# Layer-0 mixers: new schedule places for the look-ahead B-side projection (hidden-state load, weight loads, matmuls, evacuation) of the later tiles

A Trainium2 kernel in raw Bass, reviewed for correctness before it was run.

## The reference

~~~python
import math
import jax, jax.numpy as jnp
from jax import lax
import numpy as np
D_MODEL = 1024
BATCH = 1
SEQ = 2048
DEPTH = 2
DEC_BATCH = 8
DEC_SEQ = 4
PAST_LEN = 2048
PAGE_SIZE = 128
N_AB = (DEPTH + 1) // 2
N_C = DEPTH // 2
EPS = 1e-6
NEG_INF = -1e30
CHUNK = 64
A_HEADS = 8
A_KV_HEADS = 2
A_HEAD_DIM = 64
A_ROPE_DIM = A_HEAD_DIM // 4
ROPE_THETA = 500000.0
IDX_HEADS = 4
IDX_DIM = 64
IDX_ROPE_DIM = IDX_DIM // 4
TOPK_MAX = 256
Q_BLOCK = 128
A_WIDTH = A_HEADS * A_HEAD_DIM
A_KV_WIDTH = A_KV_HEADS * A_HEAD_DIM
IDX_Q_WIDTH = IDX_HEADS * IDX_DIM
B_HEADS = 4
B_QK_DIM = 64
B_V_DIM = 128
B_QK_WIDTH = B_HEADS * B_QK_DIM
B_WIDTH = B_HEADS * B_V_DIM
RET_THETA = 10000.0
C_QK_HEADS = 4
C_V_HEADS = 8
C_QK_DIM = 128
C_V_DIM = 128
C_QK_WIDTH = C_QK_HEADS * C_QK_DIM
C_WIDTH = C_V_HEADS * C_V_DIM
CONV_W = 4
C_CONV_DIM = 2 * C_QK_WIDTH + C_WIDTH
AB_SIZES = (A_WIDTH, A_KV_WIDTH, A_KV_WIDTH, IDX_Q_WIDTH, IDX_DIM, IDX_HEADS, A_WIDTH,
            B_QK_WIDTH, B_QK_WIDTH, B_WIDTH, B_WIDTH)
AB_IN = sum(AB_SIZES)
AB_OUT = A_WIDTH + B_WIDTH
C_SIZES = (C_CONV_DIM, C_WIDTH, C_V_HEADS, C_V_HEADS)
C_IN = sum(C_SIZES)
kernel_name = 'hybrid_dsa_retention_gdn_step'
F32 = jnp.float32
def _split(x, sizes):
    cuts = [int(c) for c in np.cumsum(sizes)[:-1]]
    return jnp.split(x, cuts, axis=-1)
def rmsnorm(x, g):
    xf = x.astype(F32)
    y = xf * lax.rsqrt(jnp.mean(xf * xf, axis=-1, keepdims=True) + EPS)
    return (y * g.astype(F32)).astype(x.dtype)
def l2norm(x):
    xf = x.astype(F32)
    return xf * lax.rsqrt(jnp.sum(xf * xf, axis=-1, keepdims=True) + EPS)
def rope(x, pos, rot_dim, theta):
    half = rot_dim // 2
    inv = 1.0 / (theta ** (jnp.arange(half, dtype=F32) / half))
    ang = pos.astype(F32)[:, None] * inv
    cos = jnp.cos(ang)[:, None, :]
    sin = jnp.sin(ang)[:, None, :]
    xr = x[..., :rot_dim].astype(F32)
    x1, x2 = xr[..., :half], xr[..., half:]
    rot = jnp.concatenate([x1 * cos - x2 * sin, x2 * cos + x1 * sin], axis=-1)
    return jnp.concatenate([rot.astype(x.dtype), x[..., rot_dim:]], axis=-1)
def gather_rows(x, idx):
    return jax.vmap(lambda xb, ib: xb[ib])(x, idx)
def index_scores(iq, ik, iw):
    s = jnp.einsum('bthd,bsd->bths', iq.astype(F32), ik.astype(F32)) * IDX_DIM ** -0.5
    return jnp.einsum('bths,bth->bts', jax.nn.relu(s), iw.astype(F32))
def sparse_attend(q, kg, vg, ok):
    Bn, T = q.shape[:2]
    qg = q.reshape(Bn, T, A_KV_HEADS, A_HEADS // A_KV_HEADS, A_HEAD_DIM).astype(F32)
    s = jnp.einsum('btgrd,btkgd->btgrk', qg, kg.astype(F32)) * A_HEAD_DIM ** -0.5
    s = jnp.where(ok[:, :, None, None, :], s, NEG_INF)
    p = jax.nn.softmax(s, axis=-1)
    o = jnp.einsum('btgrk,btkgd->btgrd', p, vg.astype(F32))
    return o.reshape(Bn, T, A_HEADS, A_HEAD_DIM).astype(q.dtype)
def dsa_prompt(q, k, v, iq, ik, iw, topk):
    Bn, S_ = q.shape[:2]
    nb = S_ // Q_BLOCK
    def to_blocks(t):
        return jnp.moveaxis(t.reshape((Bn, nb, Q_BLOCK) + t.shape[2:]), 1, 0)
    key_pos = jnp.arange(S_)
    def one_block(args):
        qb, iqb, iwb, t0 = args
        tpos = t0 + jnp.arange(Q_BLOCK)
        vis = key_pos[None, None, :] <= tpos[None, :, None]
        sc = jnp.where(vis, index_scores(iqb, ik, iwb), -jnp.inf)
        _, sel = lax.top_k(sc, topk)
        ok = sel <= tpos[None, :, None]
        return sparse_attend(qb, gather_rows(k, sel), gather_rows(v, sel), ok)
    out = lax.map(one_block, (to_blocks(q), to_blocks(iq), to_blocks(iw), jnp.arange(nb) * Q_BLOCK))
    return jnp.moveaxis(out, 0, 1).reshape(q.shape)
def dsa_sample(q, k_new, v_new, iq, ik_new, iw, cache_k, cache_v, cache_kidx, page_table, topk):
    DBn, T = q.shape[:2]
    past = page_table.shape[1] * PAGE_SIZE
    ik_past = cache_kidx[page_table].reshape(DBn, past, IDX_DIM)
    ik_all = jnp.concatenate([ik_past.astype(ik_new.dtype), ik_new], axis=1)
    tpos = past + jnp.arange(T)
    key_pos = jnp.arange(past + T)
    vis = key_pos[None, None, :] <= tpos[None, :, None]
    sc = jnp.where(vis, index_scores(iq, ik_all, iw), -jnp.inf)
    _, sel = lax.top_k(sc, topk)
    ok = sel <= tpos[None, :, None]
    in_past = sel < past
    lp = jnp.minimum(sel, past - 1)
    phys_page = jnp.take_along_axis(page_table, (lp // PAGE_SIZE).reshape(DBn, -1), axis=1).reshape(sel.shape)
    rows = phys_page * PAGE_SIZE + lp % PAGE_SIZE
    kp = cache_k.reshape((-1,) + cache_k.shape[2:])[rows]
    vp = cache_v.reshape((-1,) + cache_v.shape[2:])[rows]
    ln = jnp.clip(sel - past, 0, T - 1)
    kg = jnp.where(in_past[..., None, None], kp.astype(k_new.dtype), gather_rows(k_new, ln))
    vg = jnp.where(in_past[..., None, None], vp.astype(v_new.dtype), gather_rows(v_new, ln))
    return sparse_attend(q, kg, vg, ok)
def _to_chunks(t, nc, C):
    t = t.reshape((t.shape[0], nc, C) + t.shape[2:])
    return jnp.moveaxis(t, 2, 3)
def _from_chunks(o):
    Bn, nc, H, C, D = o.shape
    return jnp.moveaxis(o, 3, 2).reshape(Bn, nc * C, H, D)
def retention_chunked(q, k, v, state):
    Bn, S_, H = q.shape[:3]
    C = math.gcd(S_, CHUNK)
    nc = S_ // C
    log_g = jnp.log(1.0 - 2.0 ** (-5.0 - jnp.arange(H, dtype=F32)))
    q, k, v = (_to_chunks(t.astype(F32), nc, C) for t in (q, k, v))
    idx = jnp.arange(C, dtype=F32)
    diff = idx[:, None] - idx[None, :]
    dmask = jnp.where(diff >= 0, jnp.exp(diff[None] * log_g[:, None, None]), 0.0)
    q_dec = jnp.exp((idx + 1.0)[None, :] * log_g[:, None])
    k_dec = jnp.exp((C - 1.0 - idx)[None, :] * log_g[:, None])
    chunk_dec = jnp.exp(C * log_g)
    att = jnp.einsum('bnhid,bnhjd->bnhij', q, k) * dmask
    intra = jnp.einsum('bnhij,bnhje->bnhie', att, v)
    kv = jnp.einsum('bnhjd,hj,bnhje->bnhde', k, k_dec, v)
    def step(r, kv_n):
        return chunk_dec[None, :, None, None] * r + kv_n, r
    r_fin, r_prev = lax.scan(step, state.astype(F32), jnp.moveaxis(kv, 1, 0))
    r_prev = jnp.moveaxis(r_prev, 0, 1)
    cross = jnp.einsum('bnhid,hi,bnhde->bnhie', q, q_dec, r_prev)
    return _from_chunks(intra + cross), r_fin
def gated_delta_chunked(q, k, v, g, beta, state):
    Bn, S_, H, Dk = q.shape
    Dv = v.shape[-1]
    C = math.gcd(S_, CHUNK)
    nc = S_ // C
    q, k, v = (_to_chunks(t.astype(F32), nc, C) for t in (q, k, v))
    g = _to_chunks(g.astype(F32), nc, C)
    beta = _to_chunks(beta.astype(F32), nc, C)
    gc = jnp.cumsum(g, axis=-1)
    idx = jnp.arange(C)
    tri = idx[:, None] >= idx[None, :]
    strict = idx[:, None] > idx[None, :]
    decay = jnp.exp(jnp.where(tri, gc[..., :, None] - gc[..., None, :], -jnp.inf))
    kb = k * beta[..., None]
    m = jnp.where(strict, jnp.einsum('bnhid,bnhjd->bnhij', kb, k) * decay, 0.0)
    rhs = jnp.concatenate([v * beta[..., None], kb * jnp.exp(gc)[..., None]], axis=-1)
    sol = lax.linalg.triangular_solve(m + jnp.eye(C, dtype=F32), rhs, left_side=True,
                                      lower=True, unit_diagonal=True)
    u, w = sol[..., :Dv], sol[..., Dv:]
    qk = jnp.where(tri, jnp.einsum('bnhid,bnhjd->bnhij', q, k) * decay, 0.0)
    qd = q * jnp.exp(gc)[..., None]
    kt = k * jnp.exp(gc[..., -1:] - gc)[..., None]
    gl = jnp.exp(gc[..., -1])
    def step(s, xs):
        u_n, w_n, qk_n, qd_n, kt_n, gl_n = xs
        v_new = u_n - jnp.einsum('bhcd,bhde->bhce', w_n, s)
        o = jnp.einsum('bhcd,bhde->bhce', qd_n, s) + jnp.einsum('bhij,bhje->bhie', qk_n, v_new)
        s = s * gl_n[..., None, None] + jnp.einsum('bhcd,bhce->bhde', kt_n, v_new)
        return s, o
    xs = tuple(jnp.moveaxis(t, 1, 0) for t in (u, w, qk, qd, kt, gl))
    s_fin, o = lax.scan(step, state.astype(F32), xs)
    return _from_chunks(jnp.moveaxis(o, 0, 1)), s_fin
def causal_conv(x, prefix, w):
    T = x.shape[1]
    xp = jnp.concatenate([prefix.astype(x.dtype), x], axis=1)
    y = sum(xp[:, j:j + T] * w[j] for j in range(CONV_W))
    return jax.nn.silu(y), xp[:, T:]
def ab_project(h, pos, w_in):
    Bn, T, _ = h.shape
    qa, ka, va, iq, ik, iw, za, qb, kb, vb, zb = _split(h @ w_in, AB_SIZES)
    qa = rope(qa.reshape(Bn, T, A_HEADS, A_HEAD_DIM), pos, A_ROPE_DIM, ROPE_THETA)
    ka = rope(ka.reshape(Bn, T, A_KV_HEADS, A_HEAD_DIM), pos, A_ROPE_DIM, ROPE_THETA)
    va = va.reshape(Bn, T, A_KV_HEADS, A_HEAD_DIM)
    iq = rope(iq.reshape(Bn, T, IDX_HEADS, IDX_DIM), pos, IDX_ROPE_DIM, ROPE_THETA)
    ik = rope(ik.reshape(Bn, T, 1, IDX_DIM), pos, IDX_ROPE_DIM, ROPE_THETA)[:, :, 0]
    iw = iw * IDX_HEADS ** -0.5
    qb = rope(qb.reshape(Bn, T, B_HEADS, B_QK_DIM), pos, B_QK_DIM, RET_THETA)
    kb = rope(kb.reshape(Bn, T, B_HEADS, B_QK_DIM), pos, B_QK_DIM, RET_THETA) * B_QK_DIM ** -0.5
    vb = vb.reshape(Bn, T, B_HEADS, B_V_DIM)
    return qa, ka, va, iq, ik, iw, za, qb, kb, vb, zb
def ab_output(oa, za, ob, zb, gn_gain, w_out):
    Bn, T = oa.shape[:2]
    obf = ob.astype(F32)
    mu = jnp.mean(obf, axis=-1, keepdims=True)
    var = jnp.mean(jnp.square(obf - mu), axis=-1, keepdims=True)
    obn = (obf - mu) * lax.rsqrt(var + EPS) * gn_gain.astype(F32).reshape(B_HEADS, B_V_DIM)
    ya = oa.reshape(Bn, T, A_WIDTH) * jax.nn.silu(za)
    yb = (obn.reshape(Bn, T, B_WIDTH) * jax.nn.silu(zb.astype(F32))).astype(za.dtype)
    return jnp.concatenate([ya, yb], axis=-1) @ w_out
def c_mixer(h, w_in, conv_w, a_log, dt_bias, gdn_norm, w_out, conv_prefix, state):
    Bn, T, _ = h.shape
    qkv, z, a, b = _split(h @ w_in, C_SIZES)
    qkv, conv_new = causal_conv(qkv, conv_prefix, conv_w)
    q, k, v = _split(qkv, (C_QK_WIDTH, C_QK_WIDTH, C_WIDTH))
    rep = C_V_HEADS // C_QK_HEADS
    q = jnp.repeat(l2norm(q.reshape(Bn, T, C_QK_HEADS, C_QK_DIM)) * C_QK_DIM ** -0.5, rep, axis=2)
    k = jnp.repeat(l2norm(k.reshape(Bn, T, C_QK_HEADS, C_QK_DIM)), rep, axis=2)
    v = v.reshape(Bn, T, C_V_HEADS, C_V_DIM)
    g = -jnp.exp(a_log.astype(F32)) * jax.nn.softplus(a.astype(F32) + dt_bias.astype(F32))
    beta = jax.nn.sigmoid(b.astype(F32))
    o, s_new = gated_delta_chunked(q, k, v, g, beta, state)
    o = rmsnorm(o, gdn_norm) * jax.nn.silu(z.reshape(Bn, T, C_V_HEADS, C_V_DIM).astype(F32))
    y = o.reshape(Bn, T, C_WIDTH).astype(h.dtype) @ w_out
    return y, s_new, conv_new
def setup_inputs(seed: int = 0) -> dict:
    key = jax.random.key(seed)
    ks = iter(jax.random.split(key, 24))
    def nrm(shape, scale):
        return scale * jax.random.normal(next(ks), shape, F32)
    n_pages = PAST_LEN // PAGE_SIZE
    n_pool = (DEC_BATCH * n_pages * 5) // 4
    page_table = jax.random.permutation(next(ks), n_pool)[:DEC_BATCH * n_pages]
    page_table = page_table.reshape(DEC_BATCH, n_pages).astype(jnp.int32)
    a_log = jnp.log(jax.random.uniform(next(ks), (N_C, C_V_HEADS), F32, 1.0, 16.0))
    dt = jnp.exp(jax.random.uniform(next(ks), (N_C, C_V_HEADS), F32, math.log(1e-3), math.log(1e-1)))
    dt_bias = dt + jnp.log(-jnp.expm1(-dt))
    return {
        'x_prompt': nrm((BATCH, SEQ, D_MODEL), 1.0),
        'x_sample': nrm((DEC_BATCH, DEC_SEQ, D_MODEL), 1.0),
        'cache_k': nrm((N_AB, n_pool, PAGE_SIZE, A_KV_HEADS, A_HEAD_DIM), 1.0),
        'cache_v': nrm((N_AB, n_pool, PAGE_SIZE, A_KV_HEADS, A_HEAD_DIM), 1.0),
        'cache_kidx': nrm((N_AB, n_pool, PAGE_SIZE, IDX_DIM), 1.0),
        'state_ret': nrm((N_AB, DEC_BATCH, B_HEADS, B_QK_DIM, B_V_DIM), 0.3),
        'state_gdn': nrm((N_C, DEC_BATCH, C_V_HEADS, C_QK_DIM, C_V_DIM), 0.1),
        'state_conv': nrm((N_C, DEC_BATCH, CONV_W - 1, C_CONV_DIM), 1.0),
        'page_table': page_table,
        'norm_w': 1.0 + nrm((DEPTH, D_MODEL), 0.02),
        'w_in_ab': nrm((N_AB, D_MODEL, AB_IN), D_MODEL ** -0.5),
        'w_out_ab': nrm((N_AB, AB_OUT, D_MODEL), AB_OUT ** -0.5),
        'gn_ret': 1.0 + nrm((N_AB, B_WIDTH), 0.02),
        'w_in_c': nrm((N_C, D_MODEL, C_IN), D_MODEL ** -0.5),
        'conv_w': nrm((N_C, CONV_W, C_CONV_DIM), CONV_W ** -0.5),
        'a_log': a_log,
        'dt_bias': dt_bias,
        'gdn_norm': 1.0 + nrm((N_C, C_V_DIM), 0.02),
        'w_out_c': nrm((N_C, C_WIDTH, D_MODEL), C_WIDTH ** -0.5),
        'final_norm': 1.0 + nrm((D_MODEL,), 0.02),
    }
def reference(x_prompt, x_sample, cache_k, cache_v, cache_kidx, state_ret, state_gdn, state_conv,
              page_table, norm_w, w_in_ab, w_out_ab, gn_ret, w_in_c, conv_w, a_log, dt_bias,
              gdn_norm, w_out_c, final_norm):
    Bp, Tp = x_prompt.shape[:2]
    Ts = x_sample.shape[1]
    past = page_table.shape[1] * PAGE_SIZE
    pos_p = jnp.arange(Tp)
    pos_s = past + jnp.arange(Ts)
    topk_p = min(TOPK_MAX, Tp // 4)
    topk_s = min(TOPK_MAX, (past + Ts) // 4)
    yp, ys = x_prompt, x_sample
    kp_l, vp_l, ip_l, ks_l, vs_l, is_l = [], [], [], [], [], []
    rp_l, rs_l, gp_l, gs_l, cp_l, cs_l = [], [], [], [], [], []
    for layer in range(DEPTH):
        j = layer // 2
        if layer % 2 == 0:
            qa, ka, va, iq, ik, iw, za, qb, kb, vb, zb = ab_project(rmsnorm(yp, norm_w[layer]), pos_p, w_in_ab[j])
            oa = dsa_prompt(qa, ka, va, iq, ik, iw, topk_p)
            ob, r_new = retention_chunked(qb, kb, vb, jnp.zeros((Bp, B_HEADS, B_QK_DIM, B_V_DIM), F32))
            yp = yp + ab_output(oa, za, ob, zb, gn_ret[j], w_out_ab[j])
            kp_l.append(ka); vp_l.append(va); ip_l.append(ik); rp_l.append(r_new)
            qa, ka, va, iq, ik, iw, za, qb, kb, vb, zb = ab_project(rmsnorm(ys, norm_w[layer]), pos_s, w_in_ab[j])
            oa = dsa_sample(qa, ka, va, iq, ik, iw, cache_k[j], cache_v[j], cache_kidx[j], page_table, topk_s)
            ob, r_new = retention_chunked(qb, kb, vb, state_ret[j])
            ys = ys + ab_output(oa, za, ob, zb, gn_ret[j], w_out_ab[j])
            ks_l.append(ka); vs_l.append(va); is_l.append(ik); rs_l.append(r_new)
        else:
            zero_conv = jnp.zeros((Bp, CONV_W - 1, C_CONV_DIM), yp.dtype)
            zero_s = jnp.zeros((Bp, C_V_HEADS, C_QK_DIM, C_V_DIM), F32)
            dy, s_new, c_new = c_mixer(rmsnorm(yp, norm_w[layer]), w_in_c[j], conv_w[j], a_log[j], dt_bias[j],
                                       gdn_norm[j], w_out_c[j], zero_conv, zero_s)
            yp = yp + dy
            gp_l.append(s_new); cp_l.append(c_new)
            dy, s_new, c_new = c_mixer(rmsnorm(ys, norm_w[layer]), w_in_c[j], conv_w[j], a_log[j], dt_bias[j],
                                       gdn_norm[j], w_out_c[j], state_conv[j], state_gdn[j])
            ys = ys + dy
            gs_l.append(s_new); cs_l.append(c_new)
    y_prompt = rmsnorm(yp, final_norm)
    y_sample = rmsnorm(ys, final_norm)
    return (y_prompt, y_sample,
            jnp.stack(kp_l), jnp.stack(vp_l), jnp.stack(ip_l),
            jnp.stack(ks_l), jnp.stack(vs_l), jnp.stack(is_l),
            jnp.stack(rp_l), jnp.stack(rs_l),
            jnp.stack(gp_l), jnp.stack(gs_l),
            jnp.stack(cp_l), jnp.stack(cs_l))
_drawn_inputs = setup_inputs
def setup_inputs(seed=0):
    import zlib
    import numpy as np
    out = dict(_drawn_inputs(seed))
    spreads = {}
    factors = {'gn_ret': 5.357,
     'gdn_norm': 21.254,
     'final_norm': 8.0,
     'cache_k': 3.282,
     'cache_kidx': 2.733}
    for name, (base, spread) in spreads.items():
        noise = np.random.default_rng([zlib.crc32(name.encode()), seed]).standard_normal(out[name].shape)
        drawn = base * np.exp(spread * noise) if base else spread * noise
        out[name] = __import__('jax').numpy.asarray(drawn.astype(out[name].dtype))
    for name, factor in factors.items():
        out[name] = (out[name] * factor).astype(out[name].dtype)
    return out
~~~

## The kernel before

This version passed the check below.

Parts that the change does not touch are left out, as marked.

~~~python
import concourse.bass as bass
from concourse import mybir
from contextlib import ExitStack
import numpy as np
FP = mybir.dt.float32
BF = mybir.dt.bfloat16
I32 = mybir.dt.int32
ALU = mybir.AluOpType
ACT = mybir.ActivationFunctionType
AX = mybir.AxisListType.X
ds = bass.ds
P = 128
D = 1024
KD = D // P
SEQ, DB, DT = 2048, 8, 4
NT = SEQ // P
ROWS = (NT + 1) * P
SR = DB * DT
PAST, PAGE = 2048, 128
NPG = PAST // PAGE
HB = DB // 2
TOPK = 256
EPS = 1e-6
BIG = 1e30
FAR = 2.0 ** 100
AH, HD = 8, 64
RH, RV = 4, 128
ABW = 3140
C_QA, C_KA, C_VA, C_IQ, C_IK, C_IW, C_ZA = 0, 512, 640, 768, 1024, 1088, 1092
C_QB, C_KB, C_VB, C_ZB = 1604, 1860, 2116, 2628
A_CUTS = [(0, 512), (512, 1024), (1024, 1092)]
B_CUTS = [(1092, 1604), (1604, 2116), (2116, 2628), (2628, 3140)]
AW, NA, NB = 1092, len(A_CUTS), len(B_CUTS)
CUTS = A_CUTS + B_CUTS
LAG = 4
NHEADS17 = 17
GROUPS = 4
GT = NT // GROUPS
CH = 512
STEPS = 24
SKEYS = PAST + DT
SCH = PAST // CH + 1
CC, CIN = 2048, 3088
def units_before(g):
    return sum(GT * (k + 1) for k in range(g))
def constants():
# ... lines 47 to 49 left out
    pos = np.concatenate([np.arange(SEQ), np.tile(PAST + np.arange(DT), DB), np.zeros(ROWS - SEQ - SR)]).astype(f)
# ... lines 51 to 54 left out
    cc = np.tile(np.concatenate([c, c], 1)[:, None], (1, NHEADS17, 1))
    ss = np.tile(np.concatenate([-s, s], 1)[:, None], (1, NHEADS17, 1))
# ... lines 57 to 75 left out
    out["cdec"] = np.tile(np.exp(P * lg), (P, 1)).astype(f)
# ... lines 77 to 79 left out
    out["kside"] = np.tile((np.arange(NT) + 1.0) * P - 2 * TOPK + 0.5, (P, 1)).astype(f)
    out["cdec2"] = np.exp(P * lg)[2 * np.arange(2)[None] + (p[:, None] >= HD)].astype(f)
    out["pow2"] = np.tile(2.0 ** -(1.0 + np.arange(STEPS + 1)), (P, 1)).astype(f)
    return out
START = 1
# ... lines 85 to 104 left out
def layer0_project(nc, io, S):
    ctx = ExitStack()
    with ctx:
        def sb(name, shape, dt=FP):
            return ctx.enter_context(nc.sbuf_tensor(name, shape, dt))
# ... lines 110 to 119 left out
        PT = [ctx.enter_context(nc.psum_tensor("P0T%d" % k, [P, 512], FP)) for k in range(2)]
        PA = [ctx.enter_context(nc.psum_tensor("P0A%d" % k, [P, 512], FP)) for k in range(6)]
# ... lines 122 to 156 left out
            rows(0)
            rows(1)
            sp.dma_start(ptab[:, :], io["page_table"]).then_inc(S["ptab0_loaded"], 16)
            sp.dma_start(ident[:, :], io["ident"]).then_inc(S["c0_loaded"], 16)
            sp.dma_start(nw0[:, :], io["norm_w"][0:1, :].rearrange("a (c p) -> p (a c)", p=P),
                         allow_slow_non_contiguous=True).then_inc(S["c0_loaded"], 16)
            for n, (a, b) in enumerate(A_CUTS):
                if n == 2:
                    rows(2)
                for c in range(KD):
                    sp.dma_start(w_all[:, c, a:b], io["w_in_ab"][c * P:(c + 1) * P, a:b]).then_inc(S["w0_loaded%d" % n], 16)
            sp.wait_ge(S["ptab0_loaded"], after(16))
            for t in range(NT + 1):
                if 3 <= t + 2 <= NT:
                    rows(t + 2)
                if t < len(eighths):
                    index_pages(sp, *eighths[t])
                sp.wait_ge(S["hT_sb"], after(2 * t + 2))
                sp.dma_start(io["hT_all"][t * P:(t + 1) * P, :], hT[:, t % 3, :, :].rearrange("p c t -> p (c t)"))\
                  .then_inc(S["hT_stored%d" % (t % 3)], 16)
                store(t)
            sp.wait_ge(S["idx_kept"], after(16 * DB * NPG))
            sp.wait_ge(S["late_values"], 16 * DB * NPG)
            sp.wait_ge(S["value_kept"], after(16 * DB * NPG))
            for k in range(2):
                sp.wait_ge(S["pr_stored%d" % k], after(16 * len(range(k, NT + 1, 2))))
            for k in range(3):
                sp.wait_ge(S["hT_stored%d" % k], after(16 * len(range(k, NT + 1, 3))))
        @block.scalar
        def _(act):
            def norm(t):
                act.wait_ge(S["x0_loaded%d" % (t % 3)], after(16 * (t // 3 + 1)))
                act.wait_ge(S["rstd0_ready"], after(max(t - 1, 0)))
                act.wait_ge(S["x0_scaled"], after(t))
                act.activation(junk[:, :], x[:, t % 3, :], ACT.Square, accum_out=ssum[:, t % 2:t % 2 + 1])\
                   .then_inc(S["ss0_ready"], 1)
                act.wait_ge(S["rstd0_ready"], after(t + 1))
                act.wait_ge(S["ss0_ready"], after(t + 1))
                act.activation(x[:, t % 3, :], x[:, t % 3, :], ACT.Copy, scale=rstd[:, t % 2:t % 2 + 1])\
                   .then_inc(S["x0_scaled"], 1)
            def evacuate(t):
                act.wait_ge(S["pr_stored%d" % (t % 2)], after(16 * (t // 2)))
                for n, (a, b) in enumerate(A_CUTS):
                    u = NA * t + n
                    act.wait_ge(S["m_ps"], after(u + 1))
                    act.copy(pr[:, t % 2, a:b], PA[u % 6][:, 0:b - a]).then_inc(S["m_evac"], 1)
            act.wait_ge(S["c0_loaded"], after(32))
            norm(0)
            norm(1)
            act.wait_ge(S["ptab0_loaded"], after(16))
            quarters = [(b, part, first) for part in range(2) for b in range(DB) for first in (0, 4)]
            for t in range(NT + 1):
                if t + 2 <= NT:
                    norm(t + 2)
                evacuate(t)
                for q in quarters[2 * t:2 * t + 2]:
                    value_pages(act, *q)
        @block.vector
        def _(dve):
            dve.wait_ge(S["c0_loaded"], after(32))
            for t in range(NT + 1):
                if t >= 3:
                    dve.wait_ge(S["m_ps"], after(NA * (t - 2)))
                    dve.wait_ge(S["hT_stored%d" % (t % 3)], after(16 * (t // 3)))
                for u in range(2):
                    dve.wait_ge(S["xT_ps"], after(2 * t + u + 1))
                    dve.tensor_tensor(hT[:, t % 3, 4 * u:4 * u + 4, :],
                                      PT[u][:, :].rearrange("p (c t) -> p c t", t=P),
                                      nw0[:, 4 * u:4 * u + 4].unsqueeze(2).to_broadcast([P, 4, P]), ALU.mult)\
                       .then_inc(S["hT_sb"], 1)
        @block.tensor
        def _(pe):
            def turn(t):
                pe.wait_ge(S["x0_scaled"], after(t + 1))
                pe.wait_ge(S["hT_sb"], after(2 * t))
                for u in range(2):
                    for k in range(4):
                        c = 4 * u + k
                        ins = pe.transpose(PT[u][:, k * P:(k + 1) * P], x[:, t % 3, c * P:(c + 1) * P], ident[:, :])
                    ins.then_inc(S["xT_ps"], 1)
            def project(t):
                pe.wait_ge(S["hT_sb"], after(2 * t + 2))
                for n, (a, b) in enumerate(A_CUTS):
                    u = NA * t + n
                    if t == 0:
                        pe.wait_ge(S["w0_loaded%d" % n], after(16 * KD))
                    pe.wait_ge(S["m_evac"], after(max(u - 5, 0)))
                    for c in range(KD):
                        ins = pe.matmul(PA[u % 6][:, 0:b - a], hT[:, t % 3, c, :], w_all[:, c, a:b],
                                        start=(c == 0), stop=(c == KD - 1))
                    ins.then_inc(S["m_ps"], 1)
            pe.wait_ge(S["c0_loaded"], after(32))
            turn(0)
            for t in range(NT + 1):
                if t + 1 <= NT:
                    turn(t + 1)
                project(t)
        @block.gpsimd
        def _(pool):
            link, fresh = link_in(pool, S["pool_link"])
            pool.memset(nhalf[:, :], -0.5).then_inc(S["n0_ready"], 1)
            pool.wait_ge(S["n0_ready"], after(1))
            pool.wait_ge(S["ptab0_loaded"], after(16))
            for t in range(NT + 1):
                s = t % 2
                pool.wait_ge(S["ss0_ready"], after(t + 1))
                pool.wait_ge(S["x0_scaled"], after(max(t - 1, 0)))
                link(pool.tensor_scalar(rstd[:, s:s + 1], ssum[:, s:s + 1], 1.0 / D, EPS, ALU.mult, ALU.add))
                pool.tensor_tensor(rstd[:, s:s + 1], rstd[:, s:s + 1], nhalf[:, 0:1], ALU.pow)\
                    .then_inc(S["rstd0_ready"], 1)
                if t < len(eighths):
                    key_pages(pool, *eighths[t])
B_TURN = (1, 2, 0, 3)
FILL = 4
TWO_H = 6
def widths(t):
    return [min(CH, (t + 1) * P - c) for c in range(0, (t + 1) * P, CH)]
def mixers_order():
    steps = []
    def add(place, engine, name, *which):
        steps.append((place, engine, name, which))
    for n in range(-4, NT):
        b = 100.0 * n
        f = n + 3
        if 0 <= f < NT:
            add(b - (83 if f else 101), "sp", "load", f)
            add(b + 4 if f < 4 else b - 26, "pool", "rope", f)
            add(b + 8, "sp", "keep", f)
            add(b + 9, "pool", "values", f)
            add(b + 10, "pool", "kdecay", f)
            add(b + 10, "pe", "turn_q", f)
            add(b + 11, "pe", "turn_k", f)
            add(b + 12, "act", "copy_q", f)
            add(b + 12.5, "pe", "turn_b", f)
            add(b + 13, "act", "copy_k", f)
            add(b + 14, "act", "copy_b", f)
            add(b + 16, "act", "tanh", f)
            add(b + 17, "pool", "qdecay", f)
            add(b + 18, "pe", "ret_scores", f)
            add(b + 18.5, "pe", "ret_state", f)
            add(b + 20, "dve", "ret_mask", f)
            add(b + 22, "dve", "gates", f)
            add(b + 23, "pe", "ret_out", f)
            add(b + 25, "dve", "ret_update", f)
            add(b + 25.5, "act", "ret_copy", f)
            add(b + 29, "dve", "gn_mean", f)
            add(b + 31, "pool", "gn_centre", f)
            add(b + 37, "dve", "gn_square", f)
            add(b + 39, "pool", "gn_gate", f)
            add(b + 42, "sp", "store_yb", f)
            if f >= 2:
                units = [(c, j) for c in range(len(widths(f))) for j in range(2)]
                for k, (c, j) in enumerate(units):
                    p = b + 30 + 50.0 * k / len(units)
                    add(p, "pe", "index", f, c, j)
                    add(p + 2, "act", "relu", f, c, j)
                    add(p + 4, "dve", "weigh", f, c, j)
                add(b + 88, "dve", "bounds", f)
        g = n + 4
        if g <= NT:
            add(b - (60 if g <= TWO_H else 5), "sp", "load_h", g)
            for k in range(16):
                add(b + 8 + 5.5 * k, "pe", "project", g, k // 4, k % 4)
                add(b + 8 + 5.5 * k - 21, "sp", "load_w", g, k // 4, k % 4)
            for k in range(4):
                add(b + 8 + 5.5 * (4 * k + 3) + 1, "act", "keep_b", g, k)
        if g == NT:
            add(b + 100, "sp", "store_b", g)
        s = n + 2
        if 2 <= s < NT:
            for k in range(STEPS // 2):
                search_step(add, b + 5 + 7.0 * k, s, k)
        s = n + 1
        if 2 <= s < NT:
            for k in range(STEPS // 2, STEPS):
                search_step(add, b + 3 + 6.0 * (k - STEPS // 2), s, k)
            add(b + 80.5, "dve", "rank", s)
            add(b + 81.5, "pool", "over_mask", s)
            add(b + 81.8, "dve", "mask", s)
        elif 0 <= s < 2:
            add(b + 76, "pool", "causal", s)
        t = n
        if t >= 0:
            k = len(widths(t))
            for r in range(4):
                q = b + 20.0 * r
                for c in range(k):
                    add(q + 20.0 * c / k, "pe", "scores", t, r, c)
                    add(q + 20.0 * (c + 0.7) / k, "dve", "masked", t, r, c)
                add(q + 20, "dve", "maxima", t, r)
                add(q + 21, "act", "exp", t, r)
                d = 8.0 / k
                for c in range(k):
                    for a in range(2):
                        p = q + 23 + d * (2 * c + a)
                        add(p, "pe", "turn_p", t, r, a, c)
                        add(p + 0.3, "act", "copy_p", t, r, a, c)
                    add(p + 1.2 * d + 0.4, "pe", "times_v", t, r, c)
            add(b + 84, "dve", "inverse", t)
            add(b + 86, "pool", "gate_a", t)
            add(b + 101.5, "act", "copy_o", t)
            add(b + 102.2, "pe", "turn_o", t)
            add(b + 103, "dve", "out_a", t)
            add(b + 104, "sp", "store_ya", t)
    sample_steps(add)
    steps.sort(key=lambda s: s[0])
    order, nth, count = {}, {}, {}
    for _, engine, name, which in steps:
        order.setdefault(engine, []).append((name, which))
        count[name] = count.get(name, 0) + 1
        nth[(name,) + which] = count[name]
    return order, nth
def sample_steps(add):
    add(-380, "sp", "s_load")
    add(-317, "pool", "s_rope")
    add(-316.5, "pool", "s_select")
    add(-316, "pe", "s_turn")
    add(-315, "dve", "s_spread")
    for c in range(SCH):
        p = -310 + 22.0 * c
        if c < SCH - 1:
            add(p - 9, "sp", "s_stage", c)
            for i in range(HB):
                add(p + 3 * i, "pe", "s_blocks", c, i)
                add(p + 3 * i + 1, ("act", "dve")[i % 2], "s_copy", c, i)
        add(p + 12, "pe", "s_index", c)
        add(p + 13, "act", "s_relu", c)
        add(p + 16, "pe", "s_weight", c)
        add(p + 17, "dve", "s_score", c)
    add(-204, "dve", "s_bounds")
    for k in range(STEPS):
        add(-203 + 7.92 * k, "dve", "s_count", k)
    add(-8, "dve", "s_rank")
    for i in range(HB):
        add(60 + 10 * i, "sp", "s_store", i)
def search_step(add, place, s, k):
    if s % 2 == 0:
        add(place, "dve", "count", s, k)
    else:
        add(place, "act", "signs", s, k)
        add(place + 1.6, "act", "side", s, k)
        add(place + 3.2, "act", "move", s, k)
def layer0_mixers(nc, io, S):
    ctx = ExitStack()
    with ctx:
        def sb(name, shape, dt=FP):
            return ctx.enter_context(nc.sbuf_tensor(name, shape, dt))
        pra, prb = sb("pra", [P, AW]), sb("prb", [P, ABW - AW])
        hT, wb = sb("hT_ahead", [P, KD, P]), sb("wb", [P, 4, 2, CH])
        kT, ikT = sb("kT", [P, SEQ]), sb("ikT", [P, SEQ])
        vst = sb("vst", [P, NT, P])
        isc = sb("isc", [P, 3, SKEYS])
        sm = sb("sm", [P, 4, SEQ])
        mb = sb("mb", [P, 2, SEQ], BF)
        band, above = sb("band", [P, SKEYS], BF), sb("above", [P, SKEYS], BF)
        overm, signs = sb("overm", [P, SEQ], BF), sb("signs_out", [P, SEQ], BF)
        ident, cmask = sb("ident", [P, P]), sb("cmask_t", [P, P])
        rmask = sb("rmask_t", [P, RH * P])
        qdec, kdec, cdec2 = sb("qdec_t", [P, 4 * P]), sb("kdec_t", [P, RH]), sb("cdec2_t", [P, 2])
        pow2, kside = sb("pow2_t", [P, STEPS + 1]), sb("kside_t", [P, NT])
        ropea, ropeb = sb("ropea_t", [P, 2, NHEADS17, 16]), sb("ropeb_t", [P, 2, HD])
        gng = sb("gng", [P, RH * RV])
        qT, iqT, qkbT = sb("qT", [P, 4, 4, P]), sb("iqT", [P, 2, P]), sb("qkbT", [P, 4, P])
        qbd, attm, kd = sb("qbd", [P, 2, 2, P]), sb("attm", [P, RH * P]), sb("kd", [P, RH * HD])
        rst = sb("rst", [P, 2, RV])
        ga, tgb = sb("ga", [P, 4, AH * HD]), sb("tgb", [P, RH * RV])
        gx, gq = sb("gx", [P, RH * RV]), sb("gq", [P, RH * RV])
        rt_a, rt_b = sb("rt_a", [P, 512])[:, :], sb("rt_b", [P, 512])[:, :]
        relu = sb("relu", [P, 4, CH])
        ptT = sb("ptT", [P, 4, CH])
        oT = sb("oT_a", [P, 4 * P])
        ya, yb = sb("ya", [P, AH * HD]), sb("yb", [P, RH * RV])
        halves = sb("halves", [P, 3, STEPS + 1])
        lohi, mid, cnt = sb("lohi", [P, 3, 3]), sb("mid", [P, 3]), sb("cnt", [P, 3])
        fin = sb("fin", [P, 8])
        ph, hi_c, lo_c, cgt, need, side = [fin[:, i:i + 1] for i in range(6)]
        mxc, vmax = sb("mxc", [P, 2, 2, 4]), sb("vmax", [P, 2])
        negm, rsum, rinv = sb("negm", [P, 2, AH]), sb("rsum", [P, 2, AH]), sb("rinv", [P, AH])
        iwc = sb("iwc", [P, 2, 4])
        gsum, gsq, grs, nhalf = [sb("gn%d" % i, [P, RH]) for i in range(4)]
        s_row = isc[0:SR, 1, :]
        s_halves, s_mid, s_cnt = halves[0:SR, 1, :], mid[0:SR, 1:2], cnt[0:SR, 1:2]
        s_lo, s_hi, s_rng = [lohi[0:SR, 1, i:i + 1] for i in range(3)]
        s_staged = sm[:, 0:2, :].rearrange("p a (i k) -> p a i k", i=HB)
        s_kT = sm[:, 2:4, :].rearrange("p a (i k) -> p a i k", i=HB)
        s_pr = ptT[0:SR, 0, 0:AW - C_IQ]
        s_tab = ptT[0:SR, 1, 0:160].rearrange("p (a h d) -> p a h d", a=2, h=5)
        s_ta = ptT[0:SR, 1, 160:240].rearrange("p (h d) -> p h d", h=5)
        s_tb = ptT[0:SR, 1, 240:320].rearrange("p (h d) -> p h d", h=5)
        s_hm = ptT[:, 2, 0:P].rearrange("p (b t) -> p b t", b=HB)
        s_rep, s_wcol, s_wsel = ptT[:, 2, 128:160], ptT[:, 2, 164:165], ptT[:, 2, 168:200]
        s_tmask = ptT[0:SR, 2, 160:164]
        s_tail = ptT[:, 2, 200:216].rearrange("p (b t) -> p b t", b=HB)
        s_qm = ptT[:, 3, :].rearrange("p (b t) -> p b t", b=HB)
        def ps(name):
            return ctx.enter_context(nc.psum_tensor(name, [P, 512], FP))
        PX = [ps("PX0"), ps("PX1")]
        PS = [ps("PS0"), ps("PS1")]
        PB = ps("PB")
        PT = [ps("PT0"), ps("PT1")]
        PO = ps("PO")
        ORDER, NTH = mixers_order()
        def h_of(g):
            return vst[:, 8:16, :] if g < TWO_H and g % 2 else hT
        def b_bank(g, n):
            return PO if g < FILL and n % 2 else PB
        COLS = {t: widths(t) for t in range(NT)}
        LAST = {t: len(COLS[t]) - 1 for t in range(NT)}
        PAIRS = [(t, r) for t in range(NT) for r in range(4)]
        def nth(name, *which):
            return after(NTH[(name,) + which])
        def s_width(c):
            return CH if c < SCH - 1 else DT
        def unit(name, *which):
            return NTH[(name,) + which] - 1
        block = ctx.enter_context(nc.Block())
        @block.tensor
        def _(pe):
            def turn_q(f):
                pe.wait_ge(S["roped"], nth("rope", f))
                if f == 0:
                    pe.wait_ge(S["c_loaded"], after(16 * 9))
                if f >= 3:
                    pe.wait_ge(S["relu_done"], nth("relu", f - 1, LAST[f - 1], 1))
                elif f:
                    pe.wait_ge(S["ret_copied"], nth("ret_copy", f - 1))
# ... lines 483 to 520 left out
            def ret_state(f):
                pe.wait_ge(S["kdecayed"], nth("kdecay", f))
                pe.wait_ge(S["b_kept"], nth("keep_b", f, 1))
                for h in range(RH):
                    lo, col = HD * (h % 2), 2 * P + (h // 2) * RV
# ... lines 526 to 578 left out
            def scores(t, r, c):
# ... lines 580 to 585 left out
                for a in range(2):
# ... lines 587 to 589 left out
                    pe.matmul(PS[a][:, 0:w], qT[half, t % 4, r, :], kT[half, c * CH:c * CH + w],
                              start=True, stop=True).then_inc(S["scores_ps"], 1)
            def project(g, n, q):
                u = unit("project", g, n, q)
                if (n, q) == (0, 0):
                    pe.wait_ge(S["h_loaded"], after(16 * (g + 1)))
# ... lines 596 to 612 left out
            def times_v(t, r, c):
                v = unit("turn_p", t, r, 0, c)
                if (r, c) == (0, 0):
# ... lines 616 to 618 left out
                    else:
                        pe.wait_ge(S["b_kept"], nth("keep_b", FILL - 1, 3))
                pe.wait_ge(S["p_copied"], after(v + 2))
                blocks = COLS[t][c] // P
# ... lines 623 to 634 left out
            for name, which in ORDER["pe"]:
# ... lines 636 to 649 left out
                elif name == "scores":
                    scores(*which)
                elif name == "project":
                    project(*which)
                elif name == "turn_p":
                    turn_p(*which)
# ... lines 656 to 668 left out
        def _(act):
# ... lines 670 to 682 left out
            def tanh(f):
                act.wait_ge(S["b_kept"], nth("keep_b", f, 3))
                if f >= 4:
                    act.wait_ge(S["a_out"], nth("out_a", f - 4))
# ... lines 687 to 701 left out
            def count_signs(s, k):
                W = (s + 1) * P
# ... lines 704 to 713 left out
            def move_middle(s, k):
                m = mid[:, s % 3:s % 3 + 1]
                act.wait_ge(S["side_taken"], nth("side", s, k))
                act.activation(m, side, ACT.Identity, bias=m, scale=halves[:, s % 3, k + 1:k + 2])\
                   .then_inc(S["moved"], 1)
            def keep_b(g, n):
                a, b = B_CUTS[B_TURN[n]]
                if n == 0 and g:
                    act.wait_ge(S["ret_out_ps"], nth("ret_out", g - 1))
                    act.wait_ge(S["gates_ready"], nth("gates", g - 1))
                act.wait_ge(S["projected"], nth("project", g, n, 3))
                act.copy(prb[:, a - AW:b - AW], b_bank(g, n)[:, :]).then_inc(S["b_kept"], 1)
            def ret_copy(f):
# ... lines 727 to 762 left out
            for name, which in ORDER["act"]:
# ... lines 764 to 779 left out
                elif name == "ret_copy":
                    ret_copy(*which)
                elif name == "keep_b":
                    keep_b(*which)
                elif name == "exp":
                    exponents(*which)
# ... lines 786 to 794 left out
        def _(dve):
# ... lines 796 to 813 left out
            def bounds(f):
# ... lines 815 to 817 left out
                dve.wait_ge(S["weighed"], nth("weigh", f, LAST[f], 1))
                dve.tensor_reduce(lo, isc[:, k, 0:W], AX, ALU.min)
                link(dve.tensor_reduce(hi, isc[:, k, 0:W], AX, ALU.max))
                tail = isc[:, k, f * P:W]
                dve.tensor_tensor(tail, tail, cmask[:, :], ALU.add)
                dve.tensor_scalar(lo, lo, 0.0, None, ALU.min)
                link(dve.tensor_scalar(hi, hi, 0.0, 1e-20, ALU.max, ALU.add))
                if f % 2 == 0:
# ... lines 826 to 869 left out
            def mask(s):
                W = (s + 1) * P
# ... lines 872 to 936 left out
            def s_bounds():
                dve.wait_ge(S["s_scored"], after(SCH))
                link(dve.tensor_reduce(s_lo, s_row, AX, ALU.min))
                link(dve.tensor_reduce(s_hi, s_row, AX, ALU.max))
                tail = s_row[:, PAST:SKEYS]
                dve.tensor_tensor(tail, tail, s_tmask, ALU.add).then_inc(S["s_bounded"], 1)
                link(dve.tensor_scalar(s_lo, s_lo, 0.0, None, ALU.min))
                link(dve.tensor_scalar(s_hi, s_hi, 0.0, 1e-20, ALU.max, ALU.add))
                link(dve.tensor_tensor(s_rng, s_hi, s_lo, ALU.subtract))
# ... lines 946 to 1037 left out
        def _(pool):
            link, fresh = link_in(pool, S["pool_link"])
            def rope(f):
                pool.wait_ge(S["a_loaded"], after(48 * (f + 1)))
                pool.wait_ge(S["b_kept"], nth("keep_b", f, 0))
                if f:
                    pool.wait_ge(S["roped"], nth("rope", f - 1))
# ... lines 1045 to 1061 left out
            def values(f):
                if f >= 4:
                    pool.wait_ge(S["weighed"], nth("weigh", f - 2, LAST[f - 2], 1))
                if f == NT // 2:
                    pool.wait_ge(S["projected"], nth("project", TWO_H - 1, 3, 3))
                pool.tensor_copy(iwc[:, f % 2, :], pra[:, C_IW:C_IW + 4]).then_inc(S["iw_kept"], 1)
                pool.tensor_copy(vst[:, f, :], pra[:, C_VA:C_VA + P]).then_inc(S["values_kept"], 1)
# ... lines 1069 to 1099 left out
            def over_mask(s):
                W = (s + 1) * P
# ... lines 1102 to 1157 left out
        def _(sp):
            def load(f):
# ... lines 1160 to 1169 left out
                if f == 0:
                    for dst, src in ((ident[:, :], io["ident"]), (rmask[:, :], io["rmask"]),
# ... lines 1172 to 1174 left out
                        sp.dma_start(dst, src, allow_slow_non_contiguous=True).then_inc(S["c_loaded"], 16)
            def load_h(g):
                if g:
                    last = g - 1 if g > TWO_H else g - 2
                    if last >= 0:
                        sp.wait_ge(S["projected"], nth("project", last, 3, 3))
                sp.dma_start(h_of(g).rearrange("p c t -> p (c t)"), io["hT_all"][g * P:(g + 1) * P, :])\
                  .then_inc(S["h_loaded"], 16)
            def load_w(g, n, q):
                u = unit("load_w", g, n, q)
                a, b = B_CUTS[B_TURN[n]]
                if u >= 4:
# ... lines 1187 to 1211 left out
            def store_b(g):
                sp.wait_ge(S["b_kept"], nth("keep_b", g, 3))
                sp.dma_start(io["pr_all"][g * P:(g + 1) * P, AW:ABW], prb[:, :]).then_inc(S["sample_stored"], 16)
            def keep(f):
# ... lines 1216 to 1225 left out
            for name, which in ORDER["sp"]:
                if name == "load":
                    load(*which)
                elif name == "load_h":
                    load_h(*which)
                elif name == "load_w":
                    load_w(*which)
                elif name == "store_b":
                    store_b(*which)
# ... lines 1235 to 1256 left out
NBLK = CC // P
CONV = 4
PROJECT_SIGNALS = """
# ... lines 1260 to 1270 left out
SAMPLES_SIGNALS = """
# ... lines 1272 to 1274 left out
CONV_SIGNALS = """
# ... lines 1276 to 1282 left out
DELTA_SIGNALS = """
# ... lines 1284 to 1290 left out
LINKS = "act_link dve_link pool_link late_values"
OUTS = {"y_all": (ROWS, D), "k_all": (ROWS, 128), "v_all": (ROWS, 128), "ik_all": (ROWS, 64),
# ... lines 1293 to 1298 left out
def layer0_samples(nc, io, S):
    ctx = ExitStack()
    with ctx:
        def sb(name, shape, dt=FP):
            return ctx.enter_context(nc.sbuf_tensor(name, shape, dt))
        def ps(name):
            return ctx.enter_context(nc.psum_tensor(name, [P, 512], FP))
        K_T = [sb("kT0", [P, HB, SKEYS]), sb("kT1", [P, HB, SKEYS])]
        rows_a = sb("rows_a", [P, 8 * DB * P])
        rows_b = sb("rows_b", [P, 8 * DB * P])
        V_A = rows_a[:, :].rearrange("p (g b d) -> p g b d", g=8, b=DB)
        V_B = rows_b[:, :].rearrange("p (g b d) -> p g b d", g=8, b=DB)
# ... lines 1311 to 1343 left out
        PA = [ps("SA0"), ps("SA1")]
        PS = [ps("SS0"), ps("SS1")]
        PT = [ps("ST0"), ps("ST1")]
        PO = [ps("SO0"), ps("SO1")]
        block = ctx.enter_context(nc.Block())
        CHUNKS = [(c * CH, CH) for c in range(PAST // CH)] + [(PAST, DT)]
        NCH = len(CHUNKS)
        NEW = slice(SEQ, SEQ + SR)
# ... lines 1352 to 1420 left out
        def _(pe):
# ... lines 1422 to 1510 left out
            def times_v(u):
# ... lines 1512 to 1518 left out
                if q < 4:
                    for k in range(4):
                        pg = 4 * q + k
                        V = (V_A, V_B)[pg // 8]
# ... lines 1523 to 1694 left out
def layer0_out_and_conv(nc, io, S, ab_all):
    ctx = ExitStack()
    with ctx:
        def sb(name, shape, dt=FP):
            return ctx.enter_context(nc.sbuf_tensor(name, shape, dt))
        def ps(name):
            return ctx.enter_context(nc.psum_tensor(name, [P, 512], FP))
# ... lines 1702 to 1735 left out
        PA = [ps("QA0"), ps("QA1")]
        PS = [ps("QS0"), ps("QS1")]
        PT = [ps("QT0"), ps("QT1")]
        PB = [ps("QB0"), ps("QB1")]
        block = ctx.enter_context(nc.Block())
        NEW = slice(SEQ, SEQ + SR)
        def fold(q):
            return slice(SR * q, SR * q + SR)
        Z_CUTS = [(CC, CC + 512), (CC + 512, CC + 1024), (CC + 1024, CIN)]
        @block.sync
        def _(sp):
# ... lines 1747 to 1814 left out
            def group(G, last):
                for s in range(GT):
                    T = G * GT + s
# ... lines 1818 to 1850 left out
        def _(pe):
# ... lines 1852 to 1946 left out
            def blocks(G, sample):
                N = GT * P
# ... lines 1949 to 1985 left out
            def group(G, last):
                for s in range(GT):
                    T = G * GT + s
# ... lines 1989 to 2019 left out
        def _(act):
# ... lines 2021 to 2052 left out
            def blocks(G, sample):
                N = GT * P
# ... lines 2055 to 2082 left out
            def group(G, last):
                for s in range(GT):
                    T = G * GT + s
# ... lines 2086 to 2129 left out
        def _(dve):
# ... lines 2131 to 2202 left out
            def blocks(G, sample):
                N = GT * P
# ... lines 2205 to 2241 left out
            def group(G, last):
                for s in range(GT):
                    T = G * GT + s
# ... lines 2245 to 2283 left out
GH = 8
DELTA_TILES = NT + 1
SB = 32
SPOS = 8
SGS = 4
SG_ORDER = list(range(DB // 2, DB)) + list(range(DB // 2))
# ... lines 2290 to 2307 left out
def layer1_delta(nc, io, S, ab_all):
    ctx = ExitStack()
    with ctx:
        def sb(name, shape, dt=FP):
            return ctx.enter_context(nc.sbuf_tensor(name, shape, dt))
        def ps(name):
            return ctx.enter_context(nc.psum_tensor(name, [P, 512], FP))
        w_co = sb("w_co", [P, KD, D])
        MT = sb("MT", [P, 2, GH, P])
        X = sb("X", [P, GH, P])
# ... lines 2318 to 2323 left out
        QKD = sb("QKD", [P, 2, GH, P])
        XT = sb("XT", [P, 2, GH, P])
        kt = sb("kt", [P, 3, GH, P])
        R = sb("R", [P, GH, P])
# ... lines 2328 to 2342 left out
        T = sb("T", [P, 2, SB, SB])
        Xs = sb("Xs", [P, 2, 8, SB])
        xtmp = sb("xtmp", [P, 8, SB])
        Y = sb("Y", [P, SB, GH])
# ... lines 2347 to 2372 left out
        C = [ps("RC0"), ps("RC1"), ps("RC2")]
        L = [ps("RL0"), ps("RL1"), ps("RL2"), ps("RL3")]
        PJ = ps("RPJ")
# ... lines 2376 to 2485 left out
        def _(pe):
# ... lines 2487 to 2504 left out
            def level5_first(t):
                pe.wait_ge(S["x_ready"], after(t + 1))
                pe.wait_ge(S["MT_ready"], after(min(t + 2, NT + 1)))
                for lo in (0, 64):
                    for h in range(GH):
# ... lines 2510 to 2528 left out
            def level6_second(t):
                pe.wait_ge(S["p6_sb"], after(before(t) + 1))
                pe.wait_ge(S["QKD_ready"], after(min(t + 2, NT + 1)))
                for h in range(GH):
                    ins = pe.matmul(L[3][0:64, h * 64:(h + 1) * 64], P6[64:128, h, :], XT[64:128, t % 2, h, 64:128],
# ... lines 2534 to 2589 left out
            def turn_x(t):
                pe.wait_ge(S["x_ready"], after(t + 1))
                if live(t - 2):
                    pe.wait_ge(S["oT_ready"], after(2 * (t - 2) + 2))
                pe.wait_ge(S["qkT_ready"], after(2 * min(t + 2, NT + 1)))
                for g in range(2):
                    for k in range(4):
                        ins = pe.transpose(L[1 + g][:, k * P:(k + 1) * P], X[:, 4 * g + k, :], ident[:, :])
                    ins.then_inc(S["xt_ps"], 1)
            def turn_o(t):
                pe.wait_ge(S["og_ready"], after(t + 1))
                if live(t + 1):
                    pe.wait_ge(S["p6_sb"], after(before(t + 1) + (1 if prompt(t + 1) else 0)))
                    pe.wait_ge(S["x6_ready"], after(before(t + 1) + (1 if prompt(t + 1) else 0)))
                pe.wait_ge(S["QKD_ready"], after(min(t + 3, NT + 1)))
                for g in range(2):
                    for k in range(4):
                        ins = pe.transpose(L[2 + g][:, k * P:(k + 1) * P], o[:, 4 * g + k, :], ident[:, :])
                    ins.then_inc(S["oT_ps"], 1)
            def project(t, n, chunks):
                if chunks[0] == 0:
                    pe.wait_ge(S["oT_ready"], after(2 * t + 2))
# ... lines 2612 to 2659 left out
            for t in range(-2, NT + 2):
# ... lines 2661 to 2673 left out
                if live(t - 1):
                    if t == 1:
                        pe.wait_ge(S["w3_loaded"], after(16 * KD))
                        pe.wait_ge(S["egl_read"], after(1))
                    project(t - 1, 0, range(KD))
                if t == SPOS:
                    sample_reads(range(5, DB))
# ... lines 2681 to 2695 left out
                if live(t - 1):
                    project(t - 1, 1, range(0, 4))
                if t == SPOS:
                    sample_update(range(2, 4))
                if prompt(t + 1):
                    level5_second(t + 1)
                if live(t - 1):
                    project(t - 1, 1, range(4, KD))
                if prompt(t + 1):
                    level6_first(t + 1)
# ... lines 2706 to 2712 left out
        def _(act):
# ... lines 2714 to 2766 left out
            def out_squares(t):
                act.wait_ge(S["o_ready"], after(2 * t + 2))
                act.wait_ge(S["qk_ss"], after(min(t + 3, NT + 1)))
                act.activation(sq[:, :], flat(o[:, :, :]), ACT.Square).then_inc(S["o_sq"], 1)
            def turned_o(t):
# ... lines 2772 to 2848 left out
        def _(dve):
# ... lines 2850 to 2865 left out
            def exponents(t):
# ... lines 2867 to 2869 left out
                for h in range(GH):
                    ins = dve.scalar_tensor_tensor(dec[:, h, :], gcb[:, h, :], gcl[:, rows(t), h:h + 1], dm[:, m, :],
                                                   ALU.subtract, ALU.min)
                ins.then_inc(S["dif_ready"], 1)
            def normed(t):
# ... lines 2875 to 3138 left out
def hybrid_step(nc, io):
    ctx = ExitStack()
    with ctx:
        most = max(len(n.split()) for n in (PROJECT_SIGNALS, LAYER0_SIGNALS, SAMPLES_SIGNALS, CONV_SIGNALS, DELTA_SIGNALS))
        pool = [ctx.enter_context(nc.semaphore(f"signal{k}")) for k in range(most)]
        links = {n: ctx.enter_context(nc.semaphore(n)) for n in LINKS.split()}
        ab_all = ctx.enter_context(nc.sbuf_tensor("ab_all", [P, NT + 1, 16], FP))
# ... lines 3146 to 3159 left out
def kernel(**inputs):
# ... lines 3161 to 3183 left out
    arrays["qk_scale"] = np.tile(np.where(np.arange(GH) < 4, P ** -0.5, 1.0), (P, 1)).astype(f)
# ... lines 3185 to 3197 left out
    arrays["cdec_s"] = np.tile(np.exp(DT * lg), (P, 1)).astype(f)
# ... lines 3199 to 3204 left out
    for name, a in arrays.items():
        io[name] = nc.dram_tensor(f"in_{name}", a.shape, mybir.dt.from_np(a.dtype), kind="ExternalInput").ap()
    for name, shape in OUTS.items():
        io[name] = nc.dram_tensor(f"out_{name}", shape, FP, kind="ExternalOutput").ap()
# ... lines 3209 to 3219 left out
~~~

## The change

The layer-0 mixers phase sorts all engine steps by a place number and projects the B-side columns of tile g one tile ahead. For tiles after the first seven, the first of the four column groups is now projected in a tight burst just before the tile boundary (`b - 2 + 0.5 * k`) instead of being spread through the next tile. Its hidden-state load and four weight loads move earlier to feed the burst, and its evacuation follows straight after. The other three groups keep their places, so the tensor engine gets denser work around the boundary.

~~~diff
--- before.py
+++ after.py
@@ -313,14 +313,15 @@
                     add(p + 4, "dve", "weigh", f, c, j)
                 add(b + 88, "dve", "bounds", f)
         g = n + 4
         if g <= NT:
-            add(b - (60 if g <= TWO_H else 5), "sp", "load_h", g)
+            add(b - (60 if g <= TWO_H else 9), "sp", "load_h", g)
+            at = [b + 8 + 5.5 * k if g <= TWO_H or k >= 4 else b - 2 + 0.5 * k for k in range(16)]
             for k in range(16):
-                add(b + 8 + 5.5 * k, "pe", "project", g, k // 4, k % 4)
-                add(b + 8 + 5.5 * k - 21, "sp", "load_w", g, k // 4, k % 4)
+                add(at[k], "pe", "project", g, k // 4, k % 4)
+                add(min(at[k], b + 8 + 5.5 * k) - 21 + (g > TWO_H and k < 4) * 2, "sp", "load_w", g, k // 4, k % 4)
             for k in range(4):
-                add(b + 8 + 5.5 * (4 * k + 3) + 1, "act", "keep_b", g, k)
+                add(at[4 * k + 3] + 1, "act", "keep_b", g, k)
         if g == NT:
             add(b + 100, "sp", "store_b", g)
         s = n + 2
         if 2 <= s < NT:
~~~

## The check

The check is the build for the chip, then a run in the instruction-level simulator with its race detector on. The run must end, and the outputs must be finite and agree with the reference within bounds. The ways it can end:

A. it passes
B. a data race: two accesses to the same memory (SBUF, PSUM or DRAM) that nothing orders, a PSUM bank conflict among them
C. a semaphore race: a wait that different increments can meet, or an increment or clear that is not ordered with a wait and can change what the wait sees
D. deadlock or hang: instructions wait on each other for ever, whether the build finds the cycle, the simulator stops, or the run times out
E. NaN or inf turns up in an output or on the way
F. wrong values: finite, but they differ from the reference by more than the check allows
G. a read of memory that was never written or still holds another tile's data, or an access out of bounds
H. the build refuses the kernel: no space, an operand or instruction that the hardware rules do not allow, or a check of the builder such as low-precision accumulation
I. the chip stops the program with an error

## The review, before the run

The change only moves places in `mixers_order`. Each engine executes its sorted list in program order, so two questions decide. Does each step family keep its own order, and does any engine now wait on something that needs a later step of that same engine?

**Order and counts.** For g > 6, `project` k=0..3 sits at b-2..b-0.5. The previous tile's last one is at (b-100)+90.5 = b-9.5, and k=4 is at b+30. `load_w` k=0..3 sits at b-21..b-19.5, between b-30.5 and b+9. `keep_b` runs b-8.5 (g-1, 3), b+0.5 (g, 0), b+47.5. All families stay monotone, so every `nth` and `unit` value is unchanged. Safe.

**wb slots.** There are four slots. The visible `if u >= 4` suggests that load u waits for projection u-4. The load for (g,0,3), at b-19.5, would then wait for project (g-1,3,3) at b-9.5. SP blocks there, but no SP step that the tensor engine needs lies between those places. Safe.

**hT.** `load_h` at b-9 waits `nth("project", last, 3, 3)` with last = g-1, at b-9.5. `project` waits `h_loaded` at `16 * (g + 1)`. Safe.

**PB.** For g >= FILL every group uses PB. The visible bank choices show no other user of it at this stage. Holding the finished group until `keep_b` is harmless in itself.

**prb and the scalar queue (least trusted).** `keep_b(g, 0)` moves from b+25.5 to b+0.5. With `B_TURN[0] = 1` it overwrites columns 1604..2116, which are `C_QB` and `C_KB`. It is guarded by:

`act.wait_ge(S["ret_out_ps"], nth("ret_out", g - 1))`
`act.wait_ge(S["gates_ready"], nth("gates", g - 1))`

In one loop trip f = n+3 and g = n+4, so g-1 is exactly that trip's f. `gates` of f is at b+22 and `ret_out` of f is at b+23. The old place came after both. The new place comes before both, which is legal only if neither needs a later scalar step.

Take g = 7, n = 3, b = 300:
- act reaches `keep_b(7,0)` at 300.5 and waits for `ret_out(6)` (PE, 323) and `gates(6)` (DVE, 322).
- Behind it in the scalar list are `copy_q(6)` at 312, `copy_k(6)` at 313, `copy_b(6)` at 314 and `tanh(6)` at 316.
- `copy_b(6)` fills `qkbT` from the `turn_b` transposes. `qdecay(6)` and `ret_scores(6)` consume it, then `ret_mask(6)`, then `ret_out(6)`.
- `tanh(6)` produces `tgb`, the gate input for `gates(6)`.

So ACT waits for PE and DVE, and both wait for ACT steps queued behind the wait. The bodies of `ret_out` and `gates` are omitted, but their inputs leave no other producer. Two independent paths close the cycle, and nothing on another engine can raise `ret_out_ps` or `gates_ready`.

Relaxing the wait would not help. At 300.5 the prb columns still hold tile 6's q and k, which `kdecay` (310) and `turn_b` (312.5) have yet to read. The wait is a real hazard guard, so the early place itself is wrong.

**Earlier tiles.** For g <= 6, `at[k]` equals the old formula, the `load_w` offset is still -21, and `load_h` stays at b-60. The run therefore proceeds as before up to tile 7.

**Could something else fire first?** Before the stall, only the weight loads, one hidden-state load and four projection steps of tile 7 execute early, all under the existing semaphores. No shape, allocation, index or arithmetic changes. No race, NaN or build refusal precedes the stall. ACT stops, then PE, DVE, Pool and SP drain to their own waits.

Chances: A 3%, B 2%, C 1%, D 92%, E 0%, F 1%, G 0%, H 1%, I 0%.

Forecast: D.

## The result

The version deadlocked.

~~~text
DeadlockException: Deadlock detected!
simulate(): machine quiescent with 13 timeline(s) still parked — deadlock:
  core 0 I-13135: parked on SemWait { wait: SyncWait { sync_type: semaphore, id: 142, ant_name: Some("signal42"), wait_mode: sem_ge_imm, wait_value: Some(8), wait_reg: None }, receive_overhead_ns: 4 }
  core 0 I-16394: parked on SemWait { wait: SyncWait { sync_type: semaphore, id: 129, ant_name: Some("signal29"), wait_mode: sem_ge_imm, wait_value: Some(4), wait_reg: None }, receive_overhead_ns: 11 }
  core 0 I-19495: parked on SemWait { wait: SyncWait { sync_type: semaphore, id: 103, ant_name: Some("signal3"), wait_mode: sem_ge_imm, wait_value: Some(8), wait_reg: None }, receive_overhead_ns: 8 }
  core 0 I-20341: parked on SemWait { wait: SyncWait { sync_type: semaphore, id: 102, ant_name: Some("signal2"), wait_mode: sem_ge_imm, wait_value: Some(4), wait_reg: None }, receive_overhead_ns: 0 }
  core 0 I-8150: parked on DeviceAcquire { device: Engine { engine: PE, component: WAIT_STAGE }, role: OTHER, parts: DeviceParts { mask: 65535, mode: 0 } }
  core 0 I-8150: parked on SemWait { wait: SyncWait { sync_type: semaphore, id: 128, ant_name: Some("signal28"), wait_mode: sem_ge_imm, wait_value: Some(4), wait_reg: None }, receive_overhead_ns: 29 }
  core 0 I-8151: parked on DeviceAcquire { device: Engine { engine: PE, component: WAIT_STAGE }, role: OTHER, parts: DeviceParts { mask: 65535, mode: 0 } }
  core 0 I-8152: parked on DeviceAcquire { device: Engine { engine: PE, component: WAIT_STAGE }, role: OTHER, parts: DeviceParts { mask: 65535, mode: 0 } }
  core 0 I-8153: parked on DeviceAcquire { device: Engine { engine: PE, component: WAIT_STAGE }, role: OTHER, parts: DeviceParts { mask: 65535, mode: 0 } }
  core 0 I-8155: parked on DeviceAcquire { device: Engine { engine: PE, component: WAIT_STAGE }, role: OTHER, parts: DeviceParts { mask: 65535, mode: 0 } }
  The program has branches, so an instruction said to be still to come may never run.
  Core 0: SP is stuck at I-20341 (DMACopy, kernel.py:1226): signal2 (Sem102) is 3 and must be >= 4. ACT I-21584 (Activation, kernel.py:1551) would add 1, but comes 1549 instructions after I-13135, where ACT is stuck; 116 more instructions would add to it.
  Core 0: ACT is stuck at I-13135 (EventSemaphore, just before kernel.py:726): signal42 (Sem142) is 7 and must be >= 8. PL I-21747 (Memset, kernel.py:1691) would add 1, but comes 303 instructions after I-19495, where PL is stuck; 21 more instructions would add to it.
[cut]
~~~

## The repair

A later version passed the same check. Against the failing version:

~~~diff
--- before.py
+++ after.py
@@ -314,19 +314,19 @@
                 add(b + 88, "dve", "bounds", f)
         g = n + 4
         if g <= NT:
             add(b - (60 if g <= TWO_H else 9), "sp", "load_h", g)
             at = [b + 8 + 5.5 * k if g <= TWO_H or k >= 4 else b - 2 + 0.5 * k for k in range(16)]
             for k in range(16):
                 add(at[k], "pe", "project", g, k // 4, k % 4)
                 add(min(at[k], b + 8 + 5.5 * k) - 21 + (g > TWO_H and k < 4) * 2, "sp", "load_w", g, k // 4, k % 4)
             for k in range(4):
-                add(at[4 * k + 3] + 1, "act", "keep_b", g, k)
+                add(b + 8 + 5.5 * (4 * k + 3) + 1, "act", "keep_b", g, k)
         if g == NT:
             add(b + 100, "sp", "store_b", g)
         s = n + 2
         if 2 <= s < NT:
             for k in range(STEPS // 2):
                 search_step(add, b + 5 + 7.0 * k, s, k)
         s = n + 1
         if 2 <= s < NT:
             for k in range(STEPS // 2, STEPS):
~~~

## Why

**The fault.** The change moves an evacuation on the scalar engine ahead of steps that its own waits depend on. The line is `add(at[4 * k + 3] + 1, "act", "keep_b", g, k)`. For `g > TWO_H`, `at[3]` is b - 2 + 1.5 = b - 0.5. So `keep_b(g, 0)` falls from b + 25.5 to b + 0.5.

`keep_b` with `n == 0` first waits for `ret_out(g - 1)` and `gates(g - 1)`. In one trip f = n + 3 and g = n + 4, so g - 1 is that trip's own f. `ret_out` of f is placed at b + 23 and `gates` of f at b + 22.

**Order of events.** The first shifted tile is g = 7, in the trip n = 3, with b = 300.

- Scalar list: `keep_b(7, 0)` at 300.5, `copy_o(2)` at 301.5 (from trip n = 2, 200 + 101.5), then `copy_q(6)` 312, `copy_b(6)` 314, `tanh(6)` 316.
- Tensor list: `turn_o(2)` at 302.2, then `ret_out(6)` at 323.
- Vector list: `out_a(2)` at 303, then `gates(6)` at 322.

ACT holds at `keep_b(7, 0)` until PE runs `ret_out(6)`. PE reaches `turn_o(2)` first, and the counts say it waits there for `copy_o(2)`. That step stands behind `keep_b(7, 0)` on ACT, so the cycle is closed.

**The message.** Counting from the printed listing, the `act.copy` of `keep_b` is line 725 before the change. The one added line makes it 726. ACT is stuck just before 726 with signal42 at 7 and needing 8. `ret_out(6)` and `gates(6)` are each the seventh of their kind. With `START = 1` read as the offset in `after`, the seventh gives 8. `projected` for this step is the 116th project step, so signal42 is not that one.

The values of 4 fit the same point. The third `copy_o`, `turn_o` and `out_a` are those of tile 2. They fit PE on signal28, the unlabelled I-16394 on signal29 and SP on signal2.

The Pool Memset at 1691 and the Activation at 1551 are in `layer0_samples`. `hybrid_step` makes one pool of `signal{k}` semaphores, which suggests later reuse of the same numbers. They are not the producers missing here.

**The repair.** Its one changed line puts `keep_b` back at `b + 8 + 5.5 * (4 * k + 3) + 1`. Only `keep_b(g, 0)` with g > 6 moves. All other cases had that value already. At b + 25.5 it again follows `copy_o`, the q, k and b copies and `tanh` on ACT, so PE and DVE can reach what it waits for.

This is a cure: the waits that guard `prb` are untouched, and the cycle itself is gone. The passing version keeps the new `load_h` place, the `at` burst and the `load_w` shift, so none of these by itself caused the stop. The early result simply stays in `PB` until b + 25.5, before the next group's matmuls at b + 30.

**Not settled.** The signal numbers are not tied to names in the lines shown. Whether signal42 is `ret_out_ps` or `gates_ready` is open; the first stands first in the code. Pool's step waiting on signal3 is not identified, and the message is cut.

## On a chip

A chip would hang as well: each engine runs its own instruction stream, ACT and DVE in strict order and PE with its matmuls in program order, and ACT would wait for a semaphore that PE or DVE raises only after ACT steps queued behind the wait. This rests on the code's order and on the Trainium skill's page "Debugging Trainium Hangs", which gives unsatisfiable semaphore waits as a usual cause of hangs; it was not run on a chip.

## The review in hindsight

The review was right. The deciding step was to see that `g - 1` is the same trip's `f`, and then to place `keep_b(7,0)` at 300.5 against `ret_out(6)` at 323 and `gates(6)` at 322. The message agrees: ACT stands just before the copy of `keep_b`, one count short.

The chain it traced is not the one that closed first. It listed "Behind it in the scalar list" only steps of tile 6. It left out `copy_o(2)`, which trip n = 2 places at 301.5. The counts put PE at `turn_o(2)`, at 302.2, so PE never reached the turns of tile 6. Listing the tail steps of the previous trip, such as `add(b + 101.5, "act", "copy_o", t)`, would have shown this shorter cycle.

The claim that `kdecay` and `turn_b` had yet to read the `prb` columns was stated as fact, though no printed line shows those reads.

## What to carry to other kernels

When a step is moved in a hand-made engine schedule, place each of its waits' producers on their own engines. Then check that no producer, and no step queued ahead of a producer, needs a step now queued behind the moved one. Include the tail steps of the previous trip, whose offsets run past the trip's length. Moving a matmul earlier need not mean moving its evacuation, but check that nothing else uses the PSUM bank until then: here the early burst passed once the evacuation went back to its place.
